# A change to a kernel

A Trainium2 kernel in raw Bass. Each change is traced through the code before it is run; then its result is given, and at the end why.

## The inputs

From the reference program:

~~~python
D_MODEL = 2048
BATCH = 1
SEQ = 1024
DEPTH = 1
DEC_BATCH = 8
DEC_SEQ = 16
PAST_LEN = 512
CHUNK = 64
Q_BLOCK = 128
EPS = 1e-6
D_CONV = D_MODEL // 2
CONV_WIDTH = 3
D_ATTN = D_MODEL - D_CONV
N_HEADS = 8
HEAD_DIM = D_ATTN // (2 * N_HEADS)
V_DIM = 2 * HEAD_DIM
D_PROJ = 3 * D_CONV + 3 * D_ATTN
SPLITS = (D_CONV, 2 * D_CONV, 3 * D_CONV, 3 * D_CONV + D_ATTN, 3 * D_CONV + 2 * D_ATTN)
N_GROUPS = 4
EXPERTS_PER_GROUP = 8
N_EXPERTS = N_GROUPS * EXPERTS_PER_GROUP
TOP_K = 2
D_EXPERT = 512
kernel_name = "hymba_conv_diffattn_hiermoe_stream_step"
_drawn_inputs = setup_inputs
def setup_inputs(seed: int = 0) -> dict:
    key = jax.random.key(seed)
    ks = jax.random.split(key, 24)
    nrm = lambda k, s, sc: jax.random.normal(k, s, jnp.float32) * sc
    L = DEPTH
    return {
        "x_prompt": nrm(ks[0], (BATCH, SEQ, D_MODEL), 1.0),
        "x_sample": nrm(ks[1], (DEC_BATCH, DEC_SEQ, D_MODEL), 1.0),
        "cache_k": nrm(ks[2], (L, DEC_BATCH, PAST_LEN, N_HEADS, 2, HEAD_DIM), 1.0),
        "cache_v": nrm(ks[3], (L, DEC_BATCH, PAST_LEN, N_HEADS, V_DIM), 1.0),
        "state_conv": nrm(ks[4], (L, DEC_BATCH, CONV_WIDTH - 1, D_CONV), 1.0),
        "norm_mix": 1.0 + nrm(ks[5], (L, D_MODEL), 0.02),
        "w_in": nrm(ks[6], (L, D_MODEL, D_PROJ), D_MODEL ** -0.5),
        "conv_w": nrm(ks[7], (L, CONV_WIDTH, D_CONV), CONV_WIDTH ** -0.5),
        "lambda_q1": nrm(ks[8], (L, HEAD_DIM), 0.1),
        "lambda_k1": nrm(ks[9], (L, HEAD_DIM), 0.1),
        "lambda_q2": nrm(ks[10], (L, HEAD_DIM), 0.1),
        "lambda_k2": nrm(ks[11], (L, HEAD_DIM), 0.1),
        "head_norm": 1.0 + nrm(ks[12], (L, V_DIM), 0.02),
        "w_out": nrm(ks[13], (L, D_MODEL, D_MODEL), D_MODEL ** -0.5),
        "norm_ffn": 1.0 + nrm(ks[14], (L, D_MODEL), 0.02),
        "w_router_group": nrm(ks[15], (L, D_MODEL, N_GROUPS), D_MODEL ** -0.5),
        "b_router_group": nrm(ks[16], (L, N_GROUPS), 0.01),
        "w_router_expert": nrm(ks[17], (L, D_MODEL, N_EXPERTS), D_MODEL ** -0.5),
        "b_router_expert": nrm(ks[18], (L, N_EXPERTS), 0.01),
        "w_expert_in": nrm(ks[19], (L, N_EXPERTS, D_MODEL, 2 * D_EXPERT), D_MODEL ** -0.5),
        "w_expert_out": nrm(ks[20], (L, N_EXPERTS, D_EXPERT, D_MODEL), D_EXPERT ** -0.5),
        "norm_final": 1.0 + nrm(ks[21], (D_MODEL,), 0.02),
    }
def setup_inputs(seed=0):
    import zlib
    import numpy as np
    out = dict(_drawn_inputs(seed))
    spreads = {}
    factors = {'lambda_k1': 6.625,
     'lambda_q2': 6.894,
     'head_norm': 9.5,
     'b_router_group': 15.372,
     'b_router_expert': 14.56,
     'norm_final': 7.59,
     'norm_ffn': 3.838}
    for name, (base, spread) in spreads.items():
        noise = np.random.default_rng([zlib.crc32(name.encode()), seed]).standard_normal(out[name].shape)
        drawn = base * np.exp(spread * noise) if base else spread * noise
        out[name] = __import__('jax').numpy.asarray(drawn.astype(out[name].dtype))
    for name, factor in factors.items():
        out[name] = (out[name] * factor).astype(out[name].dtype)
    return out
~~~

## The kernel

This version passes the check below. Parts that the changes do not touch are left out, as marked.

~~~python
from contextlib import ExitStack
import numpy as np
import concourse.bass as bass
from concourse import mybir
F32 = mybir.dt.float32
F32R = mybir.dt.float32r
I32 = mybir.dt.int32
U32 = mybir.dt.uint32
ALU = mybir.AluOpType
ACT = mybir.ActivationFunctionType
AX = mybir.AxisListType
ds = bass.ds
P = 128
D = 2048
# ... lines 15 to 18 left out
TOK = PROMPT + STREAMS * NEW
NT = TOK // P
KT = D // P
# ... lines 22 to 36 left out
TOPK = 2
DE = 512
NR = GROUPS + EXPERTS
GROUP = 2 * P
# ... lines 41 to 45 left out
RAW = 6
AHEAD = 4
class Ctx:
    def __init__(self, nc, io):
        self.nc, self.io, self.in_use = nc, io, []
# ... lines 51 to 61 left out
    def hold(self, eng):
        eng.sem_inc(self.passed, 1)
# ... lines 64 to 66 left out
    nc, io, sem = c.nc, c.io, c.sem
# ... lines 68 to 85 left out
        turned, hi_done, lo_done = sem("n_turned"), sem("n_hi_done"), sem("n_lo_done")
# ... lines 87 to 207 left out
    def load(sp, n, w_cols, halves=(0, 1)):
# ... lines 209 to 213 left out
        part = slice(half * HALF, (half + 1) * HALF)
# ... lines 215 to 224 left out
    def products(pe, n, half, z, x_hi, x_lo, blocks=range(NB)):
# ... lines 226 to 256 left out
    nc, io, sem = c.nc, c.io, c.sem
# ... lines 258 to 486 left out
        nc, self.io = c.nc, c.io
# ... lines 488 to 521 left out
    nc, io, sem = c.nc, c.io, c.sem
# ... lines 523 to 710 left out
    nc, io, sem = c.nc, c.io, c.sem
# ... lines 712 to 718 left out
    BIG, SMALL = 0, 1
# ... lines 720 to 766 left out
        turned, t_kept, weighed, o_kept = sem("a_turned"), sem("a_t_kept"), sem("a_weighed"), sem("a_o_kept")
# ... lines 768 to 783 left out
        def column(h):
            return slice(QT * h, QT * h + QT)
# ... lines 786 to 1070 left out
def phase_mix_out(c, a_hi, a_lo, o_hi, o_lo, weights, z):
    nc, io, sem = c.nc, c.io, c.sem
# ... lines 1073 to 1082 left out
    with ExitStack() as mem:
# ... lines 1084 to 1124 left out
        def unit_used(eng, i):
            if i % NQ == NQ - 1:
                eng.wait_ge(z_done, pieces(i // NQ))
            else:
                eng.wait_ge(w_used, (NQ - 1) * (i // NQ) + i % NQ + 1)
        with nc.Block() as block:
# ... lines 1131 to 1230 left out
            def _(act):
# ... lines 1232 to 1235 left out
                for v in range(ROUNDS):
# ... lines 1237 to 1249 left out
                    for s in slots(v):
# ... lines 1251 to 1254 left out
                        act.activation(xgT[:, m % 2], tp[:, m % 2], ACT.Copy).then_inc(turned_kept, 1)
                for s in range(FIRST):
                    uses = sum(s in slots(v) for v in range(ROUNDS))
                    act.wait_ge(x1_stored[s], 16 * uses)
                    act.wait_ge(xg_stored[s], 16 * uses)
# ... lines 1260 to 1266 stand in the diff
    if u < UIN:
        w = c.io.w_ei.rearrange("e (u p a) n -> e u p a n", a=2, p=P)[ds(expert, 1), u, :, :, :].rearrange("e p a n -> (e p) a n")
    else:
        w = c.io.w_eo.rearrange("e (k p) (b n) -> e b p k n", p=P, n=512)[ds(expert, 1), BLOCK_OF[u - UIN], :, :, :].rearrange("e p k n -> (e p) k n")
    eng.dma_start(raw[:, r, :].rearrange("p (a n) -> p a n", a=w.shape[1]), w).then_inc(raw_loaded[r], 16)
def phase_experts(c, raw, raw_loaded, x_back, w_hi, w_lo, rows_back, rows_loaded):
    nc, io, sem = c.nc, c.io, c.sem
    UN = UIN + UOUT
    KE = DE // P
    SPL = 4
    NP = TOPK * NT
    LEAD = 3
    with ExitStack() as mem:
        def sb(name, shape, dt=F32):
            return mem.enter_context(nc.sbuf_tensor(name, shape, dt))
        x = sb("e_x", [P, 2, D])
        xT_hi, xT_lo = sb("e_xT_hi", [P, 2, KT, P], F32R), sb("e_xT_lo", [P, 2, KT, P], F32R)
        pos, rows = sb("e_pos", [P, NP], U32), sb("e_rows", [P, NP, FIELDS], I32)
        empty = sb("e_empty", [P, 2 * SLOT_GROUPS * FIELDS // 3], I32)
        twice, twice_idx = sb("e_twice", [P, SLOT_GROUPS, 4], I32), sb("e_twice_idx", [P, 1], I32)
        twice_loaded, twice_ready, x_exact = sem("e_twice_loaded"), sem("e_twice_ready"), sem("e_x_exact")
# ... lines 1288 to 1290 left out
        with ExitStack() as once:
            def first(name, shape, dt=F32):
                return once.enter_context(nc.sbuf_tensor(name, shape, dt))
# ... lines 1294 to 1313 left out
        xT, aT = sb("e_xT", [P, KT, FEW]), sb("e_aT", [P, 2, P])
        sg = act_rows = sb("e_act", [P, 2, DE])
        aT_hi, aT_lo = sb("e_aT_hi", [P, 2, KE, P], F32R), sb("e_aT_lo", [P, 2, KE, P], F32R)
# ... lines 1317 to 1320 left out
        gu_ps = mem.enter_context(nc.psum_tensor("e_gu", [P, 4, 512], F32))
        t_ps = mem.enter_context(nc.psum_tensor("e_t", [P, 2, 512], F32))
        y_ps = mem.enter_context(nc.psum_tensor("e_y_ps", [P, 2, 512], F32))
        next_loaded, table_loaded, x_cleared = sem("e_next_loaded"), sem("e_table_loaded"), sem("e_x_cleared")
        lo_done = c.sems("e_lo_done", RAW)
        hi_done, used = sem("e_hi_done"), c.sems("e_used", SPL)
        idx_ready, row_idx_ready = sem("e_idx_ready"), sem("e_row_idx_ready")
        x_loaded, x_turned, x_hi, x_kept = sem("e_x_loaded"), sem("e_x_turned"), sem("e_x_hi"), sem("e_x_kept")
        a_turned, a_hi, a_kept = sem("e_a_turned"), sem("e_a_hi"), sem("e_a_kept")
        half_done, silu_done, act_ready = sem("e_half_done"), sem("e_silu_done"), sem("e_act_ready")
        first_done, y_kept, y_stored = sem("e_first_done"), sem("e_y_kept"), sem("e_y_stored")
        HC = DE // 2
        y_free, x1_loaded = sem("e_y_free"), sem("e_x1_loaded")
# ... lines 1334 to 1342 left out
        def pairs(eng, g):
            return eng.value_load(c.group_pairs[0:1, ds(g, 1)], min_val=0, max_val=MAXG)
        def kind_of(eng, g):
# ... lines 1346 to 1358 stand in the diff
            return table[:, ds(2 * g + r, 1), f:f + 1].rearrange("p a b -> p (a b)").bitcast(F32)
        def columns_of(r, k):
            return x[:, r, :].rearrange("p (u q a) -> p u a q", a=2, q=P)[:, k // 2, k % 2, :]
        def second_bank(q):
            return t_ps[:, q, :] if q < 2 else gu_ps[:, q, :]
        with nc.Block() as block:
            @block.sync
# ... lines 1366 to 1372 stand in the diff
                sp.wait_ge(plan_ready, 1)
                count = group_count(sp)
                def body(g):
# ... lines 1376 to 1379 left out
                    with sp.If(g + 1 < count):
                        for u in range(RAW):
                            load(g + 1, nx, u)
# ... lines 1383 to 1395 stand in the diff
                for u in range(RAW):
                    sp.wait_ge(raw_loaded[u], 32 * count + 16)
# ... lines 1398 to 1400 left out
            def _(pool):
# ... lines 1402 to 1441 left out
                count = group_count(pool)
# ... lines 1443 to 1448 left out
                for n in range(LEAD, NP):
                    scatter_slots(n)
# ... lines 1451 to 1468 stand in the diff
                    pool.wait_ge(row_idx_ready, g + 1)
                    c.hold(pool)
# ... lines 1471 to 1484 stand in the diff
                    by_kind(pool, g, scatter)
                    pool.wait_ge(y_stored, 16 * (g + nx + 1))
                    pool.sem_inc(y_free, 1)
# ... lines 1488 to 1492 left out
            def _(pe):
                c.start_at_one(pe, *lo_done, a_kept, *used, y_free)
                pe.sem_inc(y_kept, 2)
                def turn_rows(g, tile, r, quads):
                    for q in quads:
                        if q >= 2:
                            pe.wait_ge(x_kept, 4 * tile + q - 1)
                            pe.wait_ge(x_exact, 4 * g + q - 1)
                        for j in range(4):
                            k = 4 * q + j
                            mm = pe.transpose(t_ps[:, q % 2, j * P:(j + 1) * P], columns_of(r, k), c.ident[:])
                        mm.then_inc(x_turned, 1)
# ... lines 1505 to 1522 left out
                def body(g):
                    here = pairs(pe, g)
                    def turn_act(r, h):
                        pe.wait_ge(act_ready, 2 * (g + here) + 2 * r + h + 1)
                        for j in range(2):
                            k = 2 * h + j
                            mm = pe.transpose(gu_ps[:, 2 * r + h, j * P:(j + 1) * P], act_rows[:, r, k * P:(k + 1) * P], c.ident[:])
                        mm.then_inc(a_turned, 1)
                    def out_half(b, r, n, h):
                        s, m = (UIN + b) % SPL, b * n + r
                        for a_part, w_part in ((aT_hi, w_hi), (aT_hi, w_lo), (aT_lo, w_hi)):
                            if b == 0:
                                if a_part is aT_hi:
                                    pe.wait_ge(a_hi, 2 * (g + here) + 2 * r + h + 1)
                                else:
                                    pe.wait_ge(a_kept, 2 * (g + here) + 2 * r + h + 2)
                            for k in (2 * h, 2 * h + 1):
                                mm = pe.matmul(y_ps[:, m % 2, :], a_part[:, r, k, :], w_part[:, s, k * 512:(k + 1) * 512],
# ... lines 1541 to 1554 stand in the diff
                        pe.wait_ge(a_kept, 2 * (g + here) + 1)
                        if n == 2:
                            turn_second()
                        def product(u, a, r, x_part, w_part, h):
                            k = 2 * u + a
                            w = w_part[:, u % SPL, a * 1024:(a + 1) * 1024].rearrange("p (b h n) -> p b h n", b=2, h=2)
                            return pe.matmul(gu_ps[:, 2 * r + h, :].rearrange("p (b n) -> p b n", b=2), x_part[:, r, k, :], w[:, :, h, :],
# ... lines 1562 to 1578 stand in the diff
                                        for h in range(2):
# ... lines 1580 to 1591 stand in the diff
                                                mm = product(u, a, r, x_part, w_part, h)
                                        if r < n - 1 or h == 0:
# ... lines 1594 to 1602 stand in the diff
                        turn_act(n - 1, 0)
                        turn_rows(g + 1, tile, 0, (1,))
# ... lines 1605 to 1629 left out
                    def side(h):
                        return slice(h * FEW, (h + 1) * FEW)
                    def up_small():
                        pe.wait_ge(x_kept, 4 * (g + here + 1))
                        pe.wait_ge(x_exact, 4 * (g + 1))
                        pe.wait_ge(a_kept, 2 * (g + here) + 1)
# ... lines 1636 to 1642 stand in the diff
                                unit = raw[:, u % RAW, :]
                            for a in range(2):
                                k = 2 * u + a
                                w = unit[:, a * 1024:(a + 1) * 1024].rearrange("p (b h n) -> p b h n", b=2, h=2)
                                for h in range(2):
                                    mm = pe.matmul(bank[side(h)], xT[:, k, :], w[:, :, h, :], start=(k == 0), stop=(k == KT - 1))
                                    if a == 0 and h == 1 and u >= AHEAD:
# ... lines 1650 to 1686 stand in the diff
            def unit_used(eng, g, u):
                eng.wait_ge(used[u % SPL], 3 * g + u // SPL + 2)
            def quad(part, r, q):
                return part[:, r, 4 * q:4 * q + 4, :]
            def bank(ps, b):
                return ps[:, b, :].rearrange("p (a b) -> p a b", a=4)
            @block.scalar
            def _(act):
                def split_hi(g, u):
                    r, s = u % RAW, u % SPL
                    act.wait_ge(raw_loaded[r], 32 * g + 16 * (u // RAW) + 16)
                    act.wait_ge(used[s], 3 * g + u // SPL + 1)
                    act.activation(w_hi[:, s, :], raw[:, r, :], ACT.Copy).then_inc(hi_done, 1)
                def copy_whole(g, u):
# ... lines 1701 to 1707 stand in the diff
                        act.activation(quad(xT_hi, r, q), bank(t_ps, q % 2), ACT.Copy).then_inc(x_hi, 1)
                for r in range(2):
                    act.activation(x[:, r, :].rearrange("p (a b) -> p a b", b=P), c.ident[:].unsqueeze(1).to_broadcast([P, KT, P]), ACT.Copy,
                                   scale=0.0).then_inc(x_cleared, 1)
# ... lines 1712 to 1720 left out
                act.wait_ge(first_ready, 2)
                keep_rows_hi(0, 0, range(4))
# ... lines 1723 to 1736 stand in the diff
                            else:
                                act.wait_ge(half_done, g + 2 * here + 2 * r + h + 1)
                            c.hold(act)
                            act.activation(sg[:, r, h * HC:(h + 1) * HC], gu_ps[:, 2 * r + h, 0:HC], ACT.Silu,
                                           scale=column(g, r, 3)).then_inc(silu_done, 1)
                        def keep_act_hi(r, h):
# ... lines 1743 to 1748 stand in the diff
                        if n == 2:
                            keep_act_hi(0, 0)
                            keep_act_hi(0, 1)
                        keep_act_hi(n - 1, 0)
                        keep_rows_hi(g + here + n, 0, (0, 1))
                        keep_act_hi(n - 1, 1)
                        keep_rows_hi(g + here + n, 0, (2, 3))
                    def keep(n, begin):
                        for b in range(UOUT):
                            for r in range(n):
# ... lines 1759 to 1761 left out
                                else:
                                    act.wait_ge(first_done, 4 * here + b + 1)
                                c.hold(act)
# ... lines 1765 to 1770 stand in the diff
                            for h in range(2):
                                product_done(UIN + 2 * i + h)
                            c.hold(act)
                            act.activation(y[:, 0, i * 512:(i + 1) * 512], y_ps[:, i, :], ACT.Copy,
                                           scale=column_twice(g, 0)).then_inc(y_kept, 2)
                        for u in range(UOUT // 2, UOUT):
                            begin(g + 1, u)
                    def group(kind):
                        n = tiles_of(kind)
                        if kind == PAIR:
# ... lines 1781 to 1799 stand in the diff
                            keep_and_begin(split_hi)
                        with act.Else():
# ... lines 1802 to 1816 stand in the diff
                        dve.tensor_copy(xT[:, 4 * q:4 * q + 4, :], bank(t_ps, q % 2)[:, :, 0:FEW]).then_inc(x_exact, 1)
                        dve.tensor_tensor(quad(xT_lo, r, q), bank(t_ps, q % 2), quad(xT_hi, r, q), ALU.subtract).then_inc(x_kept, 1)
                steps = [0]
                def then(ins):
                    steps[0] += 1
                    ins.then_inc(step, 1)
                    dve.wait_ge(step, steps[0])
# ... lines 1824 to 1890 left out
                dve.tensor_reduce(paired_col[:], held[:], AX.X, ALU.add).then_inc(columns_ready, 1)
                then(dve.tensor_scalar(full_slots[:], group_no[:], 1.0, float(FEW), ALU.min, ALU.mult))
# ... lines 1893 to 1898 stand in the diff
                dve.wait_ge(slots_ready, 1)
                then(dve.tensor_copy(rows_f[:, :, 0:2], rows[:, :, 0:2]))
# ... lines 1901 to 1920 left out
                for u in range(AHEAD):
                    split_lo(0, u)
                dve.wait_ge(plan_ready, 1)
# ... lines 1924 to 1937 stand in the diff
                                                     sg[:, r, h * HC:(h + 1) * HC], ALU.mult, ALU.mult).then_inc(act_ready, 1)
                        def keep_act_lo(r, h):
# ... lines 1940 to 1945 stand in the diff
                        if n == 2:
                            keep_act_lo(0, 0)
                            keep_act_lo(0, 1)
                        keep_act_lo(n - 1, 0)
                        keep_rows_lo(g + here + n, 0, (0, 1))
                        keep_act_lo(n - 1, 1)
                        keep_rows_lo(g + here + n, 0, (2, 3))
                    def group(kind):
                        if kind == PAIR:
                            for q in range(4):
# ... lines 1956 to 1976 stand in the diff
                            split_lo(g + 1, b)
                used_groups(dve, group_count(dve), body)
def phase_final(c, early, first_rows, first_loaded):
    nc, io, sem = c.nc, c.io, c.sem
# ... lines 1981 to 1983 left out
    with ExitStack() as mem:
        def sb(name, shape, dt=F32):
            return mem.enter_context(nc.sbuf_tensor(name, shape, dt))
# ... lines 1987 to 2071 left out
class MixWeights:
    QK, WC = 2, 4 * P
    def __init__(self, c, mem):
        nc, shape = c.nc, [P, 2, self.QK, self.WC]
        self.raw = mem.enter_context(nc.sbuf_tensor("m_w_raw", shape, F32))
        self.hi, self.lo = (mem.enter_context(nc.sbuf_tensor(f"m_w_{n}", shape, F32R)) for n in ("hi", "lo"))
        self.loaded, self.hi_done, self.split_done = c.sems("m_w_loaded", 2), c.sem("m_w_hi_done"), c.sem("m_w_split")
        self.used = c.sem("m_w_used")
# ... lines 2080 to 2103 left out
def build(nc, io):
    io.chunks = nc.dram_tensor("chunks", (3 * CH, P, TOK), F32).ap()
    io.conv_hi, io.conv_lo = (nc.dram_tensor(name, (CH, P, TOK), F32).ap() for name in ("conv_hi", "conv_lo"))
    io.o_new = nc.dram_tensor("o_new", (STREAMS * NEW, DC), F32).ap()
    io.x1 = nc.dram_tensor("x1", (TOK, D), F32).ap()
    io.xg = nc.dram_tensor("xg", (TOK, D), F32).ap()
    io.slots = nc.dram_tensor("slots", (SLOT_GROUPS * GROUP, FIELDS), I32).ap()
    io.expert_rows = nc.dram_tensor("expert_rows", (TOPK * TOK, D), F32).ap()
    with ExitStack() as stack:
        c = Ctx(nc, io)
        def sb(name, shape, dt=F32):
            return stack.enter_context(nc.sbuf_tensor(name, shape, dt))
        c.ident = sb("ident", [P, P])
# ... lines 2117 to 2136 left out
        with ExitStack() as mem:
            def cat(name):
                return mem.enter_context(nc.sbuf_tensor(name, [P, CH, TOK], F32R))
# ... lines 2140 to 2163 left out
            rows_back = mem.enter_context(nc.sbuf_tensor("rows_back", [P, TOPK, AHEAD, D], F32))
# ... lines 2165 to 2209 left out
~~~

## The check

Each version is built for the chip and then run in the instruction-level simulator with its race detector on. The run must end, and the outputs must be finite and agree with the reference within bounds. A version can fail by a data race, a semaphore race, a deadlock, NaN or inf, wrong values, a read of memory that it has not written, or a refusal by the build. The simulator fills memory that was never written with NaN and refuses most reads of bytes that still belong to an earlier tile.

## Change 1, to the kernel above

~~~diff
--- before.py
+++ after.py
@@ -1260,7 +1260,7 @@
 UIN, UOUT = KT // 2, D // 512
 BLOCK_OF = (0, 2, 1, 3)
 FEW = P // 2
-SMALL, FULL, PAIR = 1, 2, 3
+SMALL, FULL, MIXED, PAIR = 1, 2, 3, 4
 FIELDS = 6
 def load_unit(c, eng, raw, raw_loaded, expert, u):
     r = u % RAW
@@ -1346,13 +1346,14 @@
             return eng.value_load(c.group_kind[0:1, ds(g, 1)], min_val=0, max_val=PAIR)
         def by_kind(eng, g, part):
             kind = kind_of(eng, g)
-            for k in (SMALL, FULL, PAIR):
+            for k in (SMALL, FULL, MIXED, PAIR):
                 with eng.If(kind == k):
                     part(k)
         def tiles_of(k):
-            return 2 if k == PAIR else 1
-        def column_twice(g, f):
-            return twice[:, ds(g, 1), f:f + 1].rearrange("p a b -> p (a b)").bitcast(F32)
+            return 2 if k in (MIXED, PAIR) else 1
+        second_twice = empty[:].rearrange("p (g f) -> p g f", f=4)
+        def column_twice(g, f, r=0):
+            return (twice, second_twice)[r][:, ds(g, 1), f:f + 1].rearrange("p a b -> p (a b)").bitcast(F32)
         def field(g, f):
             return table[:, ds(2 * g, 2), f:f + 1].rearrange("p a b -> p (a b)")
         def column(g, r, f):
@@ -1366,7 +1367,7 @@
             def _(sp):
                 def load(g, ex, u):
                     r = u % RAW
-                    sp.wait_ge(lo_done[r], 2 * g + u // RAW + 1)
+                    sp.wait_ge(lo_done[r], 4 * g + 2 * (u // RAW) + 1)
                     load_unit(c, sp, raw, raw_loaded, ex, u)
                 for u in range(RAW):
                     load_unit(c, sp, raw, raw_loaded, 0, u)
@@ -1383,13 +1384,13 @@
                 used_groups(sp, count, body)
                 sp.dma_start(x_back[:], io.x1[RAW * P:(RAW + 1) * P, :]).then_inc(x1_loaded, 16)
                 for u in range(RAW):
-                    sp.wait_ge(lo_done[u], 2 * count + 1)
+                    sp.wait_ge(lo_done[u], 4 * count + 1)
                     sp.dma_start(raw[:, u, :], io.x1[u * P:(u + 1) * P, :]).then_inc(raw_loaded[u], 16)
                 all_pairs = pairs(sp, MAXG)
                 sp.wait_ge(y_stored, 16 * (count + all_pairs))
                 c.hold(sp)
                 for u in range(AHEAD):
-                    sp.wait_ge(lo_done[u], 2 * count + 2)
+                    sp.wait_ge(lo_done[u], 4 * count + 2)
                     for n in range(TOPK):
                         rows = slice(n * TOK + u * P, n * TOK + (u + 1) * P)
                         sp.dma_start(rows_back[:, n, u, :], io.expert_rows[rows, :]).then_inc(rows_loaded[u], 16)
@@ -1451,18 +1452,19 @@
                 pool.wait_ge(slots_stored, 16 * NP)
                 slot_tiles = io.slots.rearrange("(t p) f -> p t f", p=P)
                 pool.dma_start(table[:, 2:6, :], slot_tiles[:, 2:6, 0:4]).then_inc(next_loaded, 16)
-                first_tiles = io.slots.rearrange("(g p) f -> p g f", p=GROUP)[0:FEW, :, :]
+                slots_of_group = io.slots.rearrange("(g p) f -> p g f", p=GROUP)
                 pool.wait_ge(next_loaded, 16)
                 pool.wait_ge(x_turned, 4 * p1 + 4)
                 gather(1)
-                for h in range(2):
-                    pool.dma_start(twice[h * FEW:(h + 1) * FEW, :, :], first_tiles[:, :, 2:FIELDS]).then_inc(twice_loaded, 16)
+                for r, to in enumerate((twice, second_twice)):
+                    for h in range(2):
+                        pool.dma_start(to[h * FEW:(h + 1) * FEW, :, :], slots_of_group[r * P:r * P + FEW, :, 2:FIELDS]).then_inc(twice_loaded, 16)
                 pool.dma_start(table[:, 6:, :], slot_tiles[:, 6:, 0:4]).then_inc(table_loaded, 16)
                 halves_of_rows = io.expert_rows.rearrange("r (h n) -> (r h) n", h=2)
                 def body(g):
                     here, nx, nx2 = (pairs(pool, g + i) for i in range(3))
                     pool.wait_ge(table_loaded, 16)
-                    pool.wait_ge(twice_loaded, 32)
+                    pool.wait_ge(twice_loaded, 64)
                     pool.wait_ge(x_turned, 4 * (g + nx2 + 2))
                     gather(g + 2)
                     pool.tensor_copy(row_idx[:], field(g, 1)).then_inc(row_idx_ready, 1)
@@ -1471,14 +1473,15 @@
                     def scatter(kind):
                         pool.wait_ge(y_kept, 4 * (g + here + tiles_of(kind)) + 2)
                         c.hold(pool)
-                        if kind == SMALL:
-                            pool.wait_ge(twice_ready, 2 * g + 2)
-                            c.hold(pool)
-                            pool.indirect_dma_start(out=halves_of_rows, out_offset=bass.IndirectOffsetOnAxis(
-                                ap=twice_idx[:, 0:1].bitcast(U32), axis=0), in_=y[:, 0, 0:D // 2], in_offset=None,
-                                bounds_check=2 * TOPK * TOK - 1, oob_is_err=False).then_inc(y_stored, 16)
-                            return
+                        few = {SMALL: 0, MIXED: 1}.get(kind)
                         for r in range(tiles_of(kind)):
+                            if r == few:
+                                pool.wait_ge(twice_ready, 2 * g + 2)
+                                c.hold(pool)
+                                pool.indirect_dma_start(out=halves_of_rows, out_offset=bass.IndirectOffsetOnAxis(
+                                    ap=twice_idx[:, 0:1].bitcast(U32), axis=0), in_=y[:, r, 0:D // 2], in_offset=None,
+                                    bounds_check=2 * TOPK * TOK - 1, oob_is_err=False).then_inc(y_stored, 16)
+                                continue
                             pool.indirect_dma_start(out=io.expert_rows, out_offset=bass.IndirectOffsetOnAxis(
                                 ap=row_idx[:, r:r + 1].bitcast(U32), axis=0), in_=y[:, r, :], in_offset=None,
                                 bounds_check=TOPK * TOK - 1, oob_is_err=False).then_inc(y_stored, 16)
@@ -1541,14 +1544,18 @@
                                                start=(k == 0 and a_part is aT_hi and w_part is w_hi),
                                                stop=(k == KE - 1 and a_part is aT_lo))
                         return mm
+                    def split_ready(u):
+                        pe.wait_ge(lo_done[u % RAW], 4 * g + 2 * (u // RAW) + 2)
+                    def copy_ready(u):
+                        pe.wait_ge(lo_done[u % RAW], 4 * g + 2 * (u // RAW) + 3)
                     def out_begin(b, r, n):
                         u, m = UIN + b, b * n + r
                         if r == 0:
-                            pe.wait_ge(lo_done[u % RAW], 2 * g + u // RAW + 2)
+                            split_ready(u)
                         pe.wait_ge(y_kept, 4 * (g + here) + m + 1)
                     def out_end(b, r, n, mm):
                         mm.then_inc(used[(UIN + b) % SPL] if r == n - 1 else first_done, 1)
-                    def up_and_first(n):
+                    def up_and_first(n, few):
                         tile = g + here + n
                         pe.wait_ge(x_kept, 4 * (g + here + 1))
                         pe.wait_ge(x_exact, 4 * (g + 1))
@@ -1562,17 +1569,34 @@
                                              start=(k == 0 and x_part is xT_hi and w_part is w_hi),
                                              stop=(k == KT - 1 and x_part is xT_lo))
                         PASSES = ((xT_hi, w_hi), (xT_hi, w_lo), (xT_lo, w_hi))
+                        def second_few(u):
+                            for a in range(2):
+                                k = 2 * u + a
+                                w = raw[:, u % RAW, a * 1024:(a + 1) * 1024].rearrange("p (b h n) -> p b h n", b=2, h=2)
+                                for h in range(2):
+                                    mm = pe.matmul(gu_ps[side(h), 2, :].rearrange("p (b n) -> p b n", b=2), xT[:, k, :], w[:, :, h, :],
+                                                   start=(k == 0), stop=(k == KT - 1))
+                                    if u == UIN - 1 and a == 0:
+                                        mm.then_inc(used[u % SPL] if h == 0 else half_done, 1)
+                            mm.then_inc(lo_done[u % RAW], 1)
                         for u in range(SPL if n == 2 else 0):
-                            pe.wait_ge(lo_done[u % RAW], 2 * g + u // RAW + 2)
+                            split_ready(u)
                             for a in range(2):
                                 for x_part, w_part in PASSES:
                                     for h in range(2):
-                                        product(u, a, 0, x_part, w_part, h)
+                                        mm = product(u, a, 0, x_part, w_part, h)
+                                        if not few and a == 0 and h == 0 and x_part is xT_hi and w_part is w_hi:
+                                            mm.then_inc(lo_done[u % RAW], 1)
+                            if few:
+                                mm.then_inc(used[u], 1)
                         if n == 2:
                             pe.wait_ge(x_kept, 4 * tile)
                         for u in range(UIN):
                             s = u % SPL
-                            pe.wait_ge(lo_done[u % RAW], 2 * g + u // RAW + 2)
+                            split_ready(u)
+                            if few and u < SPL:
+                                second_few(u)
+                                continue
                             if n == 2 and u < SPL:
                                 for a in range(2):
                                     for x_part, w_part in PASSES:
@@ -1580,12 +1604,14 @@
                                             mm = product(u, a, 1, x_part, w_part, h)
                             elif u < UIN - 1:
                                 for a in range(2):
-                                    for r in range(n):
+                                    for r in range(1 if few else n):
                                         for x_part, w_part in PASSES:
                                             for h in range(2):
                                                 mm = product(u, a, r, x_part, w_part, h)
+                                                if n == 1 and u < SPL and a == 0 and h == 0 and x_part is xT_hi and w_part is w_hi:
+                                                    mm.then_inc(lo_done[u % RAW], 1)
                             else:
-                                for r in range(n):
+                                for r in range(1 if few else n):
                                     for h in range(2):
                                         for a in range(2):
                                             for x_part, w_part in PASSES:
@@ -1594,9 +1620,19 @@
                                             mm.then_inc(half_done, 1)
                             if u < UIN - 1:
                                 mm.then_inc(used[s], 1)
-                        mm.then_inc(used[(UIN - 1) % SPL], 1)
+                            if few:
+                                second_few(u)
+                        if not few:
+                            mm.then_inc(used[(UIN - 1) % SPL], 1)
                         pe.wait_ge(x_loaded, 32 * (g + 2))
                         turn_rows(g + 1, tile, 0, (0,))
+                        if few:
+                            turn_act(0, 0)
+                            turn_act(0, 1)
+                            turn_act_few(1)
+                            turn_rows(g + 1, tile, 0, (1, 2, 3))
+                            out_half_group()
+                            return
                         if n == 2:
                             turn_act(0, 0)
                             turn_act(0, 1)
@@ -1636,7 +1672,7 @@
                         bank = gu_ps[:, 0, :].rearrange("p (b n) -> p b n", b=2)
                         for u in range(UIN):
                             if u < AHEAD:
-                                pe.wait_ge(lo_done[u % RAW], 2 * g + u // RAW + 2)
+                                copy_ready(u)
                                 unit = rows_back[:, 0, u % SPL, :]
                             else:
                                 pe.wait_ge(raw_loaded[u % RAW], 32 * g + 16 * (u // RAW) + 16)
@@ -1650,37 +1686,62 @@
                                         mm.then_inc(used[u % SPL], 1)
                                     if a == 1 and h == 0 and u == UIN - 1:
                                         mm.then_inc(half_done, 1)
-                            mm.then_inc(used[u % SPL] if u < AHEAD else lo_done[u % RAW], 1)
-                    def turn_act_small():
-                        pe.wait_ge(act_ready, 2 * (g + here) + 2)
+                            if u < AHEAD:
+                                mm.then_inc(used[u % SPL], 1)
+                            else:
+                                mm.then_inc(lo_done[u % RAW], 2)
+                    def turn_act_few(r):
+                        pe.wait_ge(act_ready, 2 * (g + here) + 2 * r + 2)
                         for j in range(2):
-                            mm = pe.transpose(gu_ps[:, 0, j * P:(j + 1) * P], act_rows[:, 0, j * P:(j + 1) * P], c.ident[:])
+                            mm = pe.transpose(gu_ps[:, 2 * r, j * P:(j + 1) * P], act_rows[:, r, j * P:(j + 1) * P], c.ident[:])
                         mm.then_inc(a_turned, 2)
-                    def out_small(i):
+                    def out_first(b, bank, kept):
+                        s = (UIN + b) % SPL
+                        split_ready(UIN + b)
+                        pe.wait_ge(y_kept, 4 * (g + here) + kept + 1)
+                        if b == 0:
+                            pe.wait_ge(a_kept, 2 * (g + here) + 3)
+                        for a_part, w_part in ((aT_hi, w_hi), (aT_hi, w_lo), (aT_lo, w_hi)):
+                            for k in range(KE):
+                                mm = pe.matmul(y_ps[:, bank, :], a_part[:, 0, k, :], w_part[:, s, k * 512:(k + 1) * 512],
+                                               start=(k == 0 and a_part is aT_hi and w_part is w_hi),
+                                               stop=(k == KE - 1 and a_part is aT_lo))
+                        mm.then_inc(used[s], 1)
+                    def out_half_group():
+                        out_first(0, 0, 0)
+                        out_first(1, 1, 1)
+                        out_few(1, 0, 0, 2)
+                        out_first(2, 1, 3)
+                        out_first(3, 0, 5)
+                        out_few(1, 1, 1, 6)
+                        pe.sem_inc(first_done, 4)
+                    def out_few(r, i, bank, kept):
                         units = [UIN + 2 * i + h for h in range(2)]
                         for u in units:
                             pe.wait_ge(raw_loaded[u % RAW], 32 * g + 16 * (u // RAW) + 16)
-                        pe.wait_ge(y_kept, 4 * (g + here) + i + 1)
-                        pe.wait_ge(a_kept, 2 * (g + here) + 3)
+                        pe.wait_ge(y_kept, 4 * (g + here) + kept + 1)
+                        pe.wait_ge(a_kept, 2 * (g + here) + 2 * r + 3)
                         for k in range(KE):
                             for h, u in enumerate(units):
-                                mm = pe.matmul(y_ps[side(h), i, :], aT[:, k % 2, side(k // 2)], raw[:, u % RAW, k * 512:(k + 1) * 512],
+                                mm = pe.matmul(y_ps[side(h), bank, :], aT[:, k % 2, side(k // 2)], raw[:, u % RAW, k * 512:(k + 1) * 512],
                                                start=(k == 0), stop=(k == KE - 1))
-                                if k == KE - 2:
+                                if k == KE - 2 and r == 0:
                                     mm.then_inc(used[u % SPL], 1)
                                 if k == KE - 1:
-                                    mm.then_inc(lo_done[u % RAW], 1)
+                                    mm.then_inc(lo_done[u % RAW], 2 - r)
                     def group(kind):
                         if kind == SMALL:
                             up_small()
                             pe.wait_ge(x_loaded, 32 * (g + 2))
                             turn_rows(g + 1, g + here + 1, 0, (0,))
-                            turn_act_small()
+                            turn_act_few(0)
                             turn_rows(g + 1, g + here + 1, 0, (1, 2, 3))
                             for i in range(UOUT // 2):
-                                out_small(i)
+                                out_few(0, i, i, i)
+                        elif kind == MIXED:
+                            up_and_first(2, True)
                         else:
-                            up_and_first(tiles_of(kind))
+                            up_and_first(tiles_of(kind), False)
                             out_rest(tiles_of(kind))
                     by_kind(pe, g, group)
                 all_groups(pe, body)
@@ -1701,7 +1762,7 @@
                     r, s = u % RAW, u % SPL
                     act.wait_ge(raw_loaded[r], 32 * g + 16 * (u // RAW) + 16)
                     act.wait_ge(used[s], 3 * g + u // SPL + 1)
-                    act.activation(rows_back[:, 0, s, :], raw[:, r, :], ACT.Copy).then_inc(lo_done[r], 1)
+                    act.activation(rows_back[:, 0, s, :], raw[:, r, :], ACT.Copy).then_inc(lo_done[r], 2)
                 def keep_rows_hi(tile, r, quads):
                     for q in quads:
                         act.wait_ge(x_turned, 4 * tile + q + 1)
@@ -1723,14 +1784,16 @@
                 def body(g):
                     here = pairs(act, g)
                     def product_done(u):
-                        act.wait_ge(lo_done[u % RAW], 2 * g + u // RAW + 2)
-                    def activate_small():
+                        act.wait_ge(lo_done[u % RAW], 4 * g + 2 * (u // RAW) + 3)
+                    def silu_few(r):
                         product_done(UIN - 1)
                         c.hold(act)
-                        act.activation(sg[:, 0, 0:HC], gu_ps[:, 0, 0:HC], ACT.Silu, scale=column_twice(g, 1)).then_inc(silu_done, 2)
+                        act.activation(sg[:, r, 0:HC], gu_ps[:, 2 * r, 0:HC], ACT.Silu, scale=column_twice(g, 1, r)).then_inc(silu_done, 2)
+                    def activate_small():
+                        silu_few(0)
                         act.sem_inc(a_hi, 2)
                         keep_rows_hi(g + here + 1, 0, range(4))
-                    def activate(n):
+                    def activate(n, few):
                         def silu(r, h):
                             if r == n - 1 and h == 1:
                                 unit_used(act, g, UIN - 1)
@@ -1743,6 +1806,15 @@
                             act.wait_ge(a_turned, 2 * (g + here) + 2 * r + h + 1)
                             act.activation(aT_hi[:, r, 2 * h:2 * h + 2, :], gu_ps[:, 2 * r + h, 0:2 * P].rearrange("p (a b) -> p a b", a=2),
                                            ACT.Copy).then_inc(a_hi, 1)
+                        if few:
+                            silu(0, 0)
+                            silu(0, 1)
+                            silu_few(1)
+                            keep_act_hi(0, 0)
+                            keep_act_hi(0, 1)
+                            act.sem_inc(a_hi, 2)
+                            keep_rows_hi(g + here + n, 0, range(4))
+                            return
                         for r in range(n):
                             for h in range(2):
                                 silu(r, h)
@@ -1765,6 +1837,23 @@
                                 act.activation(y[:, r, BLOCK_OF[b] * 512:(BLOCK_OF[b] + 1) * 512], y_ps[:, m % 2, :], ACT.Copy,
                                                scale=column(g, r, 2)).then_inc(y_kept, 1)
                             begin(g + 1, b)
+                    def keep_half(begin):
+                        for i in range(UOUT // 2):
+                            for b in (2 * i, 2 * i + 1):
+                                unit_used(act, g, UIN + b)
+                                c.hold(act)
+                                act.activation(y[:, 0, BLOCK_OF[b] * 512:(BLOCK_OF[b] + 1) * 512], y_ps[:, (b + i) % 2, :], ACT.Copy,
+                                               scale=column(g, 0, 2)).then_inc(y_kept, 1)
+                                if i == 0:
+                                    begin(g + 1, b)
+                            for h in range(2):
+                                product_done(UIN + 2 * i + h)
+                            c.hold(act)
+                            act.activation(y[:, 1, i * 512:(i + 1) * 512], y_ps[:, i, :], ACT.Copy,
+                                           scale=column_twice(g, 0, 1)).then_inc(y_kept, 2)
+                            if i == 1:
+                                begin(g + 1, 2)
+                                begin(g + 1, 3)
                     def keep_small(begin):
                         for i in range(UOUT // 2):
                             begin(g + 1, i)
@@ -1781,19 +1870,23 @@
                             for q in range(4):
                                 act.wait_ge(x_turned, 4 * (g + here + 1) + q + 1)
                                 act.activation(quad(xT_hi, 1, q), second_bank(q).rearrange("p (a b) -> p a b", a=4), ACT.Copy).then_inc(x_hi, 1)
+                        if kind == MIXED:
+                            act.sem_inc(x_hi, 4)
                         if kind == SMALL:
                             activate_small()
                             act.sem_inc(hi_done, UN - AHEAD)
                         else:
                             for u in range(AHEAD, UN - 1):
                                 split_hi(g, u)
-                            activate(n)
+                            activate(n, kind == MIXED)
                             split_hi(g, UN - 1)
                         act.wait_ge(y_free, g + 1)
                         c.hold(act)
                         def keep_and_begin(begin):
                             if kind == SMALL:
                                 keep_small(begin)
+                            elif kind == MIXED:
+                                keep_half(begin)
                             else:
                                 keep(n, begin)
                         with act.If(kind_of(act, g + 1) != SMALL):
@@ -1802,15 +1895,15 @@
                             keep_and_begin(copy_whole)
                             act.sem_inc(hi_done, AHEAD)
                         act.wait_ge(table_loaded, 16)
-                        act.wait_ge(twice_loaded, 32)
+                        act.wait_ge(twice_loaded, 64)
                     by_kind(act, g, group)
                 all_groups(act, body)
             @block.vector
             def _(dve):
-                def split_lo(g, u):
+                def split_lo(g, u, done=1):
                     r, s = u % RAW, u % SPL
                     dve.wait_ge(hi_done, UN * g + u + 1)
-                    dve.tensor_tensor(w_lo[:, s, :], raw[:, r, :], w_hi[:, s, :], ALU.subtract).then_inc(lo_done[r], 1)
+                    dve.tensor_tensor(w_lo[:, s, :], raw[:, r, :], w_hi[:, s, :], ALU.subtract).then_inc(lo_done[r], done)
                 def keep_rows_lo(tile, r, quads):
                     for q in quads:
                         dve.wait_ge(x_hi, 4 * tile + q + 1)
@@ -1893,6 +1986,8 @@
                 tt(full_slots[:], full_slots[:], first_slot[:], ALU.add)
                 then(dve.scalar_tensor_tensor(steps_used[:], slots_end[:], first_slot[:], second_used[:], ALU.is_gt, ALU.add))
                 then(dve.scalar_tensor_tensor(steps_used[:], slots_end[:], full_slots[:], steps_used[:], ALU.is_gt, ALU.add))
+                then(dve.tensor_scalar(full_slots[:], second_slots[:], float(FEW), None, ALU.add))
+                then(dve.scalar_tensor_tensor(steps_used[:], slots_end[:], full_slots[:], steps_used[:], ALU.is_gt, ALU.add))
                 then(dve.tensor_scalar(held[:], start[:], first_slot[:], None, ALU.is_le))
                 tt(held[:], held[:], steps_used[:], ALU.mult)
                 dve.tensor_reduce(kind_col[:], held[:], AX.X, ALU.add).then_inc(columns_ready, 1)
@@ -1924,14 +2019,23 @@
                 keep_rows_lo(0, 0, range(4))
                 def body(g):
                     here = pairs(dve, g)
+                    def multiply_few(r):
+                        dve.wait_ge(silu_done, 2 * (g + here) + 2 * r + 2)
+                        dve.scalar_tensor_tensor(act_rows[:, r, 0:HC], gu_ps[:, 2 * r, HC:2 * HC], column_twice(g, 1, r),
+                                                 sg[:, r, 0:HC], ALU.mult, ALU.mult).then_inc(act_ready, 2)
+                    def keep_act_few(r):
+                        dve.wait_ge(a_turned, 2 * (g + here) + 2 * r + 2)
+                        dve.tensor_copy(aT[:], gu_ps[:, 2 * r, 0:2 * P].rearrange("p (a b) -> p a b", a=2)).then_inc(a_kept, 2)
                     def activate_small():
-                        dve.wait_ge(silu_done, 2 * (g + here) + 2)
-                        dve.scalar_tensor_tensor(act_rows[:, 0, 0:HC], gu_ps[:, 0, HC:2 * HC], column_twice(g, 1),
-                                                 sg[:, 0, 0:HC], ALU.mult, ALU.mult).then_inc(act_ready, 2)
-                        dve.wait_ge(a_turned, 2 * (g + here) + 2)
-                        dve.tensor_copy(aT[:], gu_ps[:, 0, 0:2 * P].rearrange("p (a b) -> p a b", a=2)).then_inc(a_kept, 2)
+                        multiply_few(0)
+                        keep_act_few(0)
                         keep_rows_lo(g + here + 1, 0, range(4))
-                    def activate(n):
+                    def rows_of_few(r):
+                        dve.wait_ge(y_free, g + 1)
+                        for h in range(2):
+                            part = slice(h * FEW, (h + 1) * FEW)
+                            dve.tensor_copy(twice_idx[part], (twice, second_twice)[r][part, ds(g, 1), 2 + h:3 + h].rearrange("p a b -> p (a b)")).then_inc(twice_ready, 1)
+                    def activate(n, few):
                         def multiply(r, h):
                             dve.wait_ge(silu_done, 2 * (g + here) + 2 * r + h + 1)
                             dve.scalar_tensor_tensor(act_rows[:, r, h * HC:(h + 1) * HC], gu_ps[:, 2 * r + h, HC:2 * HC], column(g, r, 3),
@@ -1940,6 +2044,15 @@
                             dve.wait_ge(a_hi, 2 * (g + here) + 2 * r + h + 1)
                             dve.tensor_tensor(aT_lo[:, r, 2 * h:2 * h + 2, :], gu_ps[:, 2 * r + h, 0:2 * P].rearrange("p (a b) -> p a b", a=2),
                                               aT_hi[:, r, 2 * h:2 * h + 2, :], ALU.subtract).then_inc(a_kept, 1)
+                        if few:
+                            multiply(0, 0)
+                            multiply(0, 1)
+                            multiply_few(1)
+                            keep_act_lo(0, 0)
+                            keep_act_lo(0, 1)
+                            keep_act_few(1)
+                            keep_rows_lo(g + here + n, 0, range(4))
+                            return
                         for r in range(n):
                             for h in range(2):
                                 multiply(r, h)
@@ -1956,21 +2069,26 @@
                                 dve.wait_ge(x_hi, 4 * (g + here + 1) + q + 1)
                                 dve.tensor_tensor(quad(xT_lo, 1, q), second_bank(q).rearrange("p (a b) -> p a b", a=4), quad(xT_hi, 1, q),
                                                   ALU.subtract).then_inc(x_kept, 1)
+                        done = 1 if kind == MIXED else 2
+                        if kind == MIXED:
+                            for q in range(4):
+                                dve.wait_ge(x_turned, 4 * (g + here + 1) + q + 1)
+                                dve.tensor_copy(xT[:, 4 * q:4 * q + 4, :], second_bank(q).rearrange("p (a b) -> p a b", a=4)[:, :, 0:FEW]).then_inc(x_kept, 1)
                         if kind == SMALL:
-                            dve.wait_ge(y_free, g + 1)
-                            for h in range(2):
-                                part = slice(h * FEW, (h + 1) * FEW)
-                                dve.tensor_copy(twice_idx[part], twice[part, ds(g, 1), 2 + h:3 + h].rearrange("p a b -> p (a b)")).then_inc(twice_ready, 1)
+                            rows_of_few(0)
                             activate_small()
                         else:
-                            dve.sem_inc(twice_ready, 2)
+                            if kind != MIXED:
+                                dve.sem_inc(twice_ready, 2)
                             for u in range(AHEAD, UN - 2):
-                                split_lo(g, u)
-                            activate(tiles_of(kind))
-                            split_lo(g, UN - 2)
-                            split_lo(g, UN - 1)
+                                split_lo(g, u, done)
+                            activate(tiles_of(kind), kind == MIXED)
+                            if kind == MIXED:
+                                rows_of_few(1)
+                            split_lo(g, UN - 2, done)
+                            split_lo(g, UN - 1, done)
                         dve.wait_ge(table_loaded, 16)
-                        dve.wait_ge(twice_loaded, 32)
+                        dve.wait_ge(twice_loaded, 64)
                     by_kind(dve, g, group)
                     with dve.If(kind_of(dve, g + 1) != SMALL):
                         for b in range(UOUT):
~~~

### Trace

1. The hunks, in order.
   - Kinds: `MIXED` = 3 and `PAIR` = 4. `tiles_of` gives 2 for both. `second_twice` views `empty`.
   - SP: `lo_done` thresholds double, from 2 to 4 per group.
   - Pool: two more table DMAs, `twice_loaded` 64, and the scatter takes a half-tile at `r == few`.
   - PE: `split_ready`, `copy_ready`, `second_few` (bank `gu_ps[..., 2, :]`, `xT`, `raw`), extra `lo_done` increments, `turn_act_few`, `out_first`, `out_few`, `out_half_group` (`y_ps`, `aT`, `first_done`).
   - ACT: `silu_few`, a `few` branch in `activate`, `keep_half`, and `sem_inc` on `x_hi` and `a_hi`.
   - DVE: `split_lo(done)`, one more kind term, `multiply_few`, `keep_act_few`, `rows_of_few`, and an `xT` copy from `second_bank`.

2. Space and view. `empty` has 2·SLOT_GROUPS·6/3 = 4·SLOT_GROUPS words, so `"p (g f) -> p g f", f=4` gives the shape of `twice`. Nothing is allocated. Both 64-row halves are filled for both r, which is four DMAs and 64. Is `empty` still a DMA source at that point? Its readers are in omitted lines. The overwrite follows `slots_stored, 16 * NP`, and nothing printed contradicts that order.

3. Kind count. An end past the first slot, past +64, past the second tile and past the second tile +64 gives 1, 2, 3, 4. For group 0 `full_slots` equals `first_slot`, so it is at least FULL, and its first `split_lo(0, u)` suits it. The new `full_slots` write comes after a `then` that waited, so the old value has been read.

4. `lo_done`. UN = 12 and RAW = 6 give two units per slot and group, each worth 2, starting at 1.
   - FULL, u=0: DVE adds 1 and the first product adds 1.
   - FULL, u=4..11: `done` = 2.
   - PAIR: the early loop adds the second 1 for u<4.
   - SMALL: a copy adds 2 and `copy_ready` wants 4g+3. For u=4..7 PE adds 2, and `out_few(0, ...)` adds 2.
   - MIXED: DVE adds 1, then `second_few` or `out_few(1, ...)` adds 1.
   The load of unit 6 waits for 4g+3, after both increments of unit 0. Unit 7 ends at 4g+5, which `product_done(7)` asks for. At the tail, splits for group `count` give 4·count+2, as SP expects. This closes.

5. `used` and `half_done` in MIXED. Units 0..3 increment `used[u]` in the early loop, units 4..6 in the second. Unit 7 increments it at `second_few`, a=0, h=0. Units 8..11 do so in `out_first`. That is three per slot. TensorE matmuls complete in program order, so the increment on the later matmul covers the r=0 products. `half_done` gets two from r=0 and one from `second_few`, the three that `g + 2 * here` expects. No shortfall.

6. Does `second_few` read a whole `xT`? DVE copies four quads and each adds 1 to `x_kept`. PE has `pe.wait_ge(x_kept, 4 * tile)` with tile = g+here+2 before the second loop. The old `xT` was awaited through `x_exact`. The next overwrite waits for `x_hi`, which follows `x_turned` from a transpose issued after all the matmuls. The two sides start separately in bank 2, on partitions 0-63 and 64-127, which are different quadrants. Legal and ordered.

7. `y_ps`. Let base = 4(g+here); `y_kept` starts at base+2.
   - Keeps bring it to +3 (b0, bank 0), +4 (b1, bank 1), +6 (few 0, bank 0), +7 (b2, bank 1), +8 (b3, bank 0), +10 (few 1, bank 1).
   - PE waits: +1, +2, +3, +4, +6, +7. Each one covers the last keep of the bank it rewrites.
   - ACT reads bank `(b + i) % 2` = 0, 1, 1, 0, the same banks.
   The next group starts from +10 = 4·2+2. `BLOCK_OF` sends units 8 and 9 to blocks 0 and 2, which match `y[:, 1, 0:512]` on the two sides. Closed.

8. Can ACT's `begin(g + 1, 2)` deadlock? It needs raw slot 2, freed by `out_few(1, 0, ...)` on unit 8, which comes before it. Slots 0 and 1 were freed by units 6 and 7. The scatter waits for `twice_ready` 2g+2, supplied by `rows_of_few(1)`, and `y_free` comes from the previous store. No cycle.

9. The `sem_inc` instructions without a preceding wait. The Trainium skill's PSUM page says that a sequencer-only instruction waits only for prior instructions to be dispatched, so an increment on one is not a completion signal. Four of them, among others:
   - `pe.sem_inc(first_done, 4)`: no MIXED wait uses it, and earlier increments are old. Harmless.
   - `act.sem_inc(x_hi, 4)`: between the previous `keep_rows_hi` and it stand ACT waits on PE outputs that need later ACT keeps. For later groups that closes. For group 0 it is left open.
   - SMALL `act.sem_inc(a_hi, 2)`: no `keep_act_hi` of that group is in flight, and no wait of that group reads it.
   - MIXED: `keep_act_hi(0, 1)` is followed at once by `act.sem_inc(a_hi, 2)`. This one needs values.

10. Values for `a_hi`, with B = 2(g+here). `keep_act_hi(0, 0)` adds 1 on completion and `keep_act_hi(0, 1)` adds 1 on completion. The bare increment adds 2. DVE's `keep_act_lo(0, 1)` waits for `a_hi` ≥ B+2. The intended supply is the two activations. Can the bare increment meet it? ACT's last wait before it is `a_turned` ≥ B+2, which only holds the activation's start. Once that activation is dispatched the sequencer may add 2, giving B+3 or B+2, while `aT_hi[:, 0, 2:4, :]` is still being written. The wait at B+1 in `keep_act_lo(0, 0)` can be met the same way.

11. Does anything else order them? DVE's earlier instructions are `multiply_few(1)` and `keep_act_lo(0, 0)`, and neither depends on the second activation. `keep_act_few(1)` comes afterwards. The early read would take unfinished `aT_hi`, and DVE would read bank 1 while ACT reads it. `c.hold` is itself a `sem_inc`, and its use shows no drain. So one wait can be met by different increments of `a_hi`. In the PAIR branch every `a_hi` increment sits on its activation, so this appears only in MIXED.

12. Does MIXED run? It needs a group that holds 129 to 192 rows. 2304 assignments over 32 experts average 72, so that depends on the routing skew and is not certain. If `sem_inc` is executed behind the engine's completed work, the order would also hold.

13. Weighing. The counters, banks, slots and table views all close. The one fault is the unordered `act.sem_inc(a_hi, 2)` behind `keep_act_hi(0, 1)`, a semaphore race that comes before its data race on `aT_hi`. It is possible rather than certain, since it needs a MIXED group. If the version passes, the riskiest access is `second_few` reading `xT`, closed by `pe.wait_ge(x_kept, 4 * tile)`. The forecast is a semaphore race, with substantial room for a pass.

Verdict before the run: it fails with a semaphore race (chance of passing: 49 in 100).

### Result

The version failed with a semaphore race.

~~~text
SemaphoreRace: Activation (I-12178) increments semaphore 148:e_x_hi from 16 to 20 and is not ordered after DVE (I-13029)'s wait for it >= 15, which can be met by Activation (I-11882) (incremented it to 15) and also by this update: on hardware the wait may pass after either.
~~~

## Trying a fix

The bare `act.sem_inc(x_hi, 4)` of a MIXED group lifts `e_x_hi` from 16 to 20. DVE's wait for 15 is `keep_rows_lo(3, 0, ...)` at q=2, meant to be met by the activation of `keep_rows_hi` that gives 15. PE's `turn_rows` at q=3 waits for `x_kept` 4 * tile + 2, so quads 0 and 1 are ordered through PE's later products; quads 2 and 3 are not. Step 9 wrongly closed this case. The increment must follow completion of the tile's four activations, at 4 * (g + here + 1). An ACT wait on `x_hi` itself gives that for every DVE wait on that tile. The bare `act.sem_inc(a_hi, 2)` has the same slip: before it `a_hi` must reach 2 * (g + here) + 2.

~~~diff
--- before.py
+++ after.py
@@ -1813,4 +1813,5 @@
                             keep_act_hi(0, 0)
                             keep_act_hi(0, 1)
+                            act.wait_ge(a_hi, 2 * (g + here) + 2)
                             act.sem_inc(a_hi, 2)
                             keep_rows_hi(g + here + n, 0, range(4))
@@ -1872,4 +1873,5 @@
                                 act.activation(quad(xT_hi, 1, q), second_bank(q).rearrange("p (a b) -> p a b", a=4), ACT.Copy).then_inc(x_hi, 1)
                         if kind == MIXED:
+                            act.wait_ge(x_hi, 4 * (g + here + 1))
                             act.sem_inc(x_hi, 4)
                         if kind == SMALL:
~~~

Both bare increments now come after the increments that the DVE waits counted. Both thresholds are reached by activations already issued on ACT, so the waits cannot deadlock, and no total changes. The remaining risk is a second fault behind the first: the `first_done` increment, the reuse of `empty`, or a MIXED group 0 that reads `second_twice` before `twice_loaded`. The counts for `lo_done`, `used` and `y_kept` close on recount, so a pass is more likely than not. Chance of passing: 77 in 100.

The patched version passed the check.

The pass shows that the simulator reported no race, deadlock or wrong value in this run of the guarded version; the patched version was not run on a chip. It cures the fault. The `a_hi` wait was tested only together with the other. ACT gives up queueing the increments before its own activations finish. Two phrases go too far: "quads 2 and 3 are not" holds, among later groups, only after a SMALL group, and "must follow completion": following DVE's waits would also do.

## Why change 1 failed

An increment that a wait did not count is safe when it is ordered after that wait, or after the increments that the wait counted. The Trainium skill's PSUM page supplies why queue position gives neither: a sequencer instruction waits only for earlier ones to be dispatched, not completed. Before the change every printed `x_hi` increment sat on the activation that it reports.

What leaves the last two quads open is a preceding SMALL group. After the other kinds, PE waits in the output products for `y_kept` values that need ACT keeps queued behind the row keeps, and ACT then waits for those products. After SMALL, `out_few(0, i, i, i)` asks only for base+1 and base+2, which are already there. For FULL and PAIR this rests on `out_begin` and `keep`, since `out_rest` is left out; the message does not print the preceding kind.

Chip harm from the reported pair is unclear (not run), since other ACT work and waits lie between. Were the increment early, DVE would subtract an unfinished `xT_hi`.

The trace in hindsight. Steps 9 to 11 gave the right mechanism but settled on `a_hi`; the reported semaphore is `x_hi`.
- Step 9, "For later groups that closes": false. The reported update belongs to a later group, with `g + here` = 3, and the closing chain is missing when the group before it is SMALL.
- Step 13, "The one fault": false. By the rule there were two such increments, and the patched version guards both.

Step 12's doubts are settled: a MIXED group ran, and the checker does not order `sem_inc` behind unfinished engine work. Step 2 rested on omitted lines; the passing run reported nothing against it. Steps 10 and 11 hold by the code, though no message named `a_hi`.

To carry over. When a new branch tops up a semaphore with a bare `sem_inc` after engine instructions that increment the same one, check that the bare increment is ordered after each wait that it could meet, or after the increments that this wait counted. Waiting on the same queue for their full count is one way to get the second. Test that for every kind of preceding group.
